# A change to a kernel

A Trainium2 kernel in raw Bass. Each change is traced through the code before it is run; then its result is given, and at the end why.

## The inputs

From the reference program:

~~~python
D_MODEL = 1024
BATCH = 1
SEQ = 512
DEPTH = 2
N_EVEN = (DEPTH + 1) // 2
N_ODD = DEPTH // 2
HG_HEADS = 4
HG_DK = 128
HG_DV = 128
HG_WIDTH = HG_HEADS * HG_DK
HG_CHUNK = 32
CV_CH = D_MODEL - HG_HEADS * HG_DV
CV_K = 31
IN_COLS = 4 * HG_WIDTH + 2 * CV_CH
POOL_WINDOWS = (2, 4, 8, 16)
POOL_GROUPS = len(POOL_WINDOWS)
POOL_CH = D_MODEL // POOL_GROUPS
MEM_LEN = 256
XA_HEADS = 4
XA_DH = D_MODEL // XA_HEADS
D_FF = -(-(8 * D_MODEL) // (3 * 256)) * 256
ALPHA = (2 * DEPTH) ** 0.25
BETA = (8 * DEPTH) ** -0.25
LN_EPS = 1e-5
RMS_EPS = 1e-6
N_A_LAYERS = DEPTH // 2
N_B_LAYERS = DEPTH - N_A_LAYERS
GLA_HEADS = 4
GLA_KEY_DIM = D_MODEL // 2
GLA_VAL_DIM = D_MODEL
GLA_HK = GLA_KEY_DIM // GLA_HEADS
GLA_HV = GLA_VAL_DIM // GLA_HEADS
GLA_GATE_RANK = 16
GLA_GATE_NORM = 16.0
GLA_CHUNK = 64
A_PROJ = 2 * GLA_KEY_DIM + 2 * GLA_VAL_DIM + GLA_GATE_RANK
SWA_HEAD_DIM = 64
SWA_Q_HEADS = D_MODEL // SWA_HEAD_DIM
SWA_GROUP = 8
SWA_KV_HEADS = SWA_Q_HEADS // SWA_GROUP
def setup_inputs(seed=0):
    out = dict(first_inputs(seed))
    for name, value in second_inputs(seed + 1).items():
        if name != "x":
            out[name + "_2"] = value
    return out
def setup_inputs(seed=0):
    import zlib
    import numpy as np
    out = dict(_drawn_inputs(seed))
    spreads = {}
    factors = {'lb_param': 4.502,
     'mem_ln_g': 8.0,
     'mem_ln_b': 3.469,
     'hg_norm_g': 8.0,
     'cv_b': 5.804,
     'cv_ln_g': 8.0,
     'cv_ln_b': 8.0,
     'pool_scale': 6.3,
     'a_onorm_2': 4.872,
     'kv_norm_2': 8.0,
     'b_sinks_2': 35.172,
     'ln_mlp_2': 3.784,
     'ln_final_2': 7.449}
    for name, (base, spread) in spreads.items():
        noise = np.random.default_rng([zlib.crc32(name.encode()), seed]).standard_normal(out[name].shape)
        drawn = base * np.exp(spread * noise) if base else spread * noise
        out[name] = __import__('jax').numpy.asarray(drawn.astype(out[name].dtype))
    for name, factor in factors.items():
        out[name] = (out[name] * factor).astype(out[name].dtype)
    return out
~~~

## The kernel

This version passes the check below. Parts that the changes do not touch are left out, as marked.

~~~python
import math
from contextlib import ExitStack
import numpy as np
import concourse.bass as bass
from concourse import mybir
F32 = mybir.dt.float32
F32R = mybir.dt.float32r
U32 = mybir.dt.uint32
ACT = mybir.ActivationFunctionType
ALU = mybir.AluOpType
AX = mybir.AxisListType
D, T, P = 1024, 512, 128
KT = D // P
TT = T // P
# ... lines 15 to 20 left out
HEADS = 4
# ... lines 22 to 30 left out
UNITS = {}
N_UNITS = 0
for _name, _n in STAGES:
    UNITS[_name] = N_UNITS
# ... lines 35 to 79 left out
def plan_banks():
    used, full = [0] * 8, [0] * 8
    def fill(key, bank, unit=None):
# ... lines 83 to 89 left out
        for key, b, unit in fills:
# ... lines 91 to 103 left out
    def norm(name, has_mean=True):
# ... lines 105 to 107 left out
    def gla():
# ... lines 109 to 120 left out
    def linear_attention(name, filler):
        for h in range(HEADS):
            fill((name, "scores", h), 4)
            fill((name, "kend", h), 5)
            if filler:
                pair(*filler[2 * h])
            if h:
                fill((name, "ssq", h - 1), 6 + h % 2)
            fill((name, "o", h, 0), 6 + h % 2)
            fill((name, "ds", h, 0), 4)
            fill((name, "ds", h, 1), 5)
            if filler:
                pair(*filler[2 * h + 1])
            fill((name, "ds", h, 2), 4)
            fill((name, "ds", h, 3), 5)
        fill((name, "ssq", HEADS - 1), 6)
# ... lines 137 to 215 left out
    pairs("gq", 2), pairs("gk", 2), pairs("gg", 4), pairs("gv", 4)
    gla()
# ... lines 218 to 229 left out
    queries_ahead("sq", swa, SWA_ITEMS + 2)
# ... lines 231 to 236 left out
SUMMED = 2
HG_FILLER = [("mk0", j) for j in range(4)] + [("mv0", j) for j in range(4)]
# ... lines 239 to 260 left out
    def next(self, name, k=1):
        self.n[name] = self.n.get(name, 0) + k
        self.eng.wait_ge(self.sems[name], self.n[name])
    def skip(self, name, k):
        self.n[name] = self.n.get(name, 0) + k
SIGNALS = [
    "x_hi",
# ... lines 268 to 274 stand in the diff
    "xn_ready",
    "memsq_ready", "memz_ready", "memn_ready", "mem_ready",
    "lbd_ready", "lbe_ready",
    "f_ready", "logf_ready", "b_ready",
# ... lines 279 to 289 left out
def build(nc, x, mem, params, consts, table, w_gk2, sinks, w, out):
    scratch = nc.dram_tensor("rel_scratch", [16, 384], F32, kind="Internal").ap()
    with ExitStack() as ctx:
        def sb(stack, name, shape, dt=F32):
            return stack.enter_context(nc.sbuf_tensor(name, shape, dt))
        def new_sem(name):
            return ctx.enter_context(nc.semaphore(name))
# ... lines 297 to 316 left out
        kend_hg = sb(alias, "kend_hg", [P, KT, T])[:, KT // 2:, :]
# ... lines 318 to 321 left out
        ones = sb(ctx, "ones", [P, P])
# ... lines 323 to 326 left out
        sq = sb(ctx, "sq", [P, 2, T])
        mean = sb(ctx, "mean", [P, T])
        rstd = sb(ctx, "rstd", [P, T])
# ... lines 330 to 347 left out
        hb = sb(mixer, "hb", [P, HEADS, T])
        hk = sb(mixer, "hk", [P, HEADS, T])
        hq = sb(mixer, "hq", [P, HEADS, T])
        hv = sb(mixer, "hv", [P, TT, HEADS * P])
        hg = sb(mixer, "hg", [P, HEADS, T])
# ... lines 353 to 355 left out
        heb = sb(mixer, "heb", [P, T])
        henb = sb(mixer, "henb", [P, T])
# ... lines 358 to 361 left out
        keys, values = [mk, mk1], [mv, mv1]
# ... lines 363 to 381 left out
        mh = sb(second, "mh", [P, 2, 2, T])
        kend_gla = sb(alias, "kend_gla", [P, TT, 2 * P])[:, :, :]
# ... lines 384 to 389 left out
        gb = sb(gla_mem, "gb", [P, HEADS, T])
        gk = sb(gla_mem, "gk", [P, HEADS, T])
        gq = sb(gla_mem, "gq", [P, HEADS, T])
        gv = sb(gla_mem, "gv", [P, TT, D])
        geb = sb(gla_mem, "geb", [P, T])
        genb = sb(gla_mem, "genb", [P, T])
# ... lines 396 to 416 left out
        def bank(key):
            return banks[FILL[key][0]]
        def wait_full(eng, key, i=None):
            b, _, _, unit, n, per = FILL[key]
            if unit is None:
                eng.wait_ge(bank_full[b], at(i, per, n))
            else:
                eng.wait_ge(unit_used, at(i, per, unit + 1))
        def wait_free(eng, key, i=None):
# ... lines 426 to 428 left out
        def wait_drained(eng, key, i=None):
            b, n, per = FILL[key][:3]
            eng.wait_ge(bank_free[b], at(i, per, n + 1))
        def free(ins, key):
            ins.then_inc(bank_free[FILL[key][0]], 1)
# ... lines 434 to 463 left out
        def _(pool):
# ... lines 465 to 467 left out
            pool.memset(ones[:, :], 1.0).then_inc(ones_ready, 1)
# ... lines 469 to 496 left out
        def _(pe):
            seen = Seen(pe, sem)
            def mm(dst, a, b, start, stop):
                return pe.matmul(dst, a, b, start=start, stop=stop)
            def mm3(dst, a, b, start, stop):
                mm(dst, a[0], b[0], start, False)
                mm(dst, a[0], b[1], False, False)
                return mm(dst, a[1], b[0], False, stop)
            def full(ins, key):
                b, _, _, unit, _, _ = FILL[key]
                ins.then_inc(bank_full[b] if unit is None else unit_used, 1)
# ... lines 508 to 513 left out
            def feature_unit(stage, j, src=xtile, n=T, ready=None):
# ... lines 515 to 518 left out
                for k in range(KT):
                    if ready:
                        ready(k)
                    for m in range(2):
                        last = mm3(bank((stage, j, m))[:, 0:n], weights(c, k * 256 + m * P, P), src(k), k == 0, k == KT - 1)
                        if k == KT - 1:
                            full(last, (stage, j, m))
            def token_unit(stage, j, src, tiles, n=256):
# ... lines 527 to 529 left out
                each = tiles // per
                for m in range(per):
# ... lines 532 to 538 left out
                    full(last, (stage, j, m))
            def layer_norm_sums(name, x_at, wait_tile, tiles=KT):
                mean_, sq_ = (name, "mean"), (name, "sq")
                seen.next("sq_used", tiles - SUMMED - 1)
                wait_free(pe, mean_)
# ... lines 544 to 559 stand in the diff
                layer_norm_sums(name, xs_at, lambda k: wait_drained(pe, keys_[k]))
# ... lines 561 to 572 stand in the diff
                        a = slice(t * P, (t + 1) * P)
                        mm(bank(tok)[:, t:t + 1], sum_q[:, a], ones[:, 0:1], True, False)
                        for m in range(SUMMED):
                            last = mm(bank(tok)[:, t:t + 1], sq[:, m, a], ones[:, 0:1], False, m == SUMMED - 1)
                    full(last, tok)
            def mem_src(k):
                return memh[:, k, :], meml[:, k, :]
            def filler(stage):
# ... lines 581 to 585 left out
            def linear_attention(name, chunk, kq, kpad, v_at, eb_kend, dv, filler):
                q, k, kend, states = kq[0], kq[1], eb_kend, kq[2]
                cpt = P // chunk
                slots = 8
                w_ = dv * P
                def unit(j):
                    if filler:
                        stage, jj = filler[j]
# ... lines 594 to 597 left out
                def square_sum(h):
# ... lines 599 to 601 left out
                    for d in range(dv):
                        last = mm(bank(key)[:, :], ones[:, :], sq[:, 1 - d, :], d == 0, d == dv - 1)
                    full(last, key)
                def open_head(h):
                    seen.next("kq_ready")
                    wait_free(pe, (name, "scores", h))
                    for t in range(TT):
                        a = slice(t * P, (t + 1) * P)
                        last = mm(bank((name, "scores", h))[:, a], k[:, h, a], q[:, h, a], True, True)
                    full(last, (name, "scores", h))
                    wait_free(pe, (name, "kend", h))
                    for t in range(TT):
                        a = slice(t * P, (t + 1) * P)
                        last = pe.transpose(bank((name, "kend", h))[:, a], kend[:, a], ident[:, :])
                    full(last, (name, "kend", h))
                for h in range(HEADS):
# ... lines 618 to 622 left out
                    wait_drained(pe, (name, "kend", h))
                    for d in range(dv):
                        wait_free(pe, (name, "o", h, d))
                        for t in range(TT):
                            a = slice(t * P, (t + 1) * P)
                            mm(bank((name, "o", h, d))[:, a], v_at(t, h * w_ + d * P, P), sum_x[:, a], t == 0, False)
# ... lines 629 to 637 left out
                    def across_chunks(t):
                        wait_drained(pe, (name, "ds", h, t))
                        for c in range(t * cpt, (t + 1) * cpt):
# ... lines 641 to 643 left out
                            for d in range(dv):
                                s = (c % slots) * w_ + d * P
                                end = c == T // chunk - 1
# ... lines 647 to 712 left out
            def chunks(name, ready):
# ... lines 714 to 731 left out
                def down(tag, c, chunk, i=None):
                    pe.wait_ge(w_lo_ready, at(i, per, c + 1))
                    pe.wait_ge(sem["h_ready"], at(i, 4, 2 * (base + chunk) + 2))
# ... lines 735 to 830 left out
                token_unit("gv", j, xtile, TT)
# ... lines 832 to 862 left out
            def swa(it):
# ... lines 864 to 867 left out
                if it < SWA_ITEMS:
                    hp, nn = it // 2, it % 2
                    if nn == 0:
                        wait_drained(pe, ("sq", hp // 2, 1))
# ... lines 872 to 882 left out
                if it >= 2:
# ... lines 884 to 888 left out
                    for j in range(2):
                        wait_drained(pe, ("swa", "pT", g, j))
                        for n in range(2):
                            blk = 2 * nn + n
                            for kt in range(2):
# ... lines 894 to 896 left out
                                last = mm(bank(key)[64 * j:64 * j + 64, blk * P:(blk + 1) * P], vt[:, v:v + 64],
                                          spT[:, g % 2, j, (2 * n + kt) * P:(2 * n + kt + 1) * P],
                                          kt == 0 or blk == 0, kt == 1)
                    if nn == 1:
                        full(last, key)
                if 1 <= it <= SWA_ITEMS:
                    g = it - 1
                    nn = g % 2
                    for j in range(2):
# ... lines 906 to 908 left out
                        pv = mh[:, g % 2, j, :]
                        for s_ in range(1 if nn == 0 else 0, 4):
                            last = pe.transpose(bank(key)[:, s_ * P:(s_ + 1) * P], pv[:, s_ * P:(s_ + 1) * P], ident[:, :])
                        full(last, key)
            queries_ahead("sq", swa, SWA_ITEMS + 2, tile_ready)
# ... lines 914 to 918 left out
        def _(act):
            seen = Seen(act, sem)
            steps = Tally(act, act_steps)
            def give(ins, name):
                ins.then_inc(sem[name], 1)
            def split_hi(c, i=None, per=0):
                if c >= N_UNITS:
                    return
                act.wait_ge(raw_loaded[c % 2], at(i, 8 * per, 16 * (c // 2 + 1)))
                if c >= 2:
                    act.wait_ge(unit_used, at(i, per, c - 1))
                act.activation(w_hi[:, c % 2, :], w_raw[:, c % 2, :], ACT.Copy).then_inc(w_hi_ready, 1)
            def drain(key, dst, src, func=ACT.Copy, i=None, **kw):
                wait_full(act, key, i)
                free(act.activation(dst, src, func, **kw), key)
            def drain_pair(stage, j, dst, n=T, func=ACT.Copy, **kw):
                for m in range(2):
                    drain((stage, j, m), dst(m), bank((stage, j, m))[:, 0:n], func, **kw)
            def high(k, src, scale=None, dst=None):
                kw = {} if scale is None else {"scale": scale}
                give(act.activation((xh if dst is None else dst)[:, k, :], src, ACT.Copy, **kw), "x_hi")
            def square(k, src):
                if k == 2 or k >= 4:
                    seen.next("sq_used")
                give(act.activation(sq[:, k % 2, :], src, ACT.Square), "sq_ready")
            def inverse_root(dst, name):
                steps.step(act.activation(dst, dst, ACT.Ln))
                steps.wait()
                give(act.activation(dst, dst, ACT.Exp, scale=-0.5), name)
            def mean_stats(name, n, count=T, split=None):
# ... lines 949 to 957 stand in the diff
                wait_drained(act, (name, "sq"))
                inverse_root(rstd[:, :], "rstd_ready")
            def apply_norm(param, l, then, n, stage=None):
                def copy_out(j):
# ... lines 962 to 967 left out
                for k in range(KT):
                    if stage is None:
                        if k == 4:
                            split_hi(n + 1)
                    elif k in (1, 4):
                        copy_out(k // 3)
                        split_hi(n + 2 + k // 3)
                    seen.next("zn_ready")
                    give(act.activation(xs[:, k, :], xs[:, k, :], ACT.Identity, scale=col(f"{param}_g{l}", k),
# ... lines 977 to 987 left out
            def residual(keys, c0, n_units, norm, n=D, first=0):
                for j in range(n_units):
                    if j >= first:
                        split_hi(c0 + j + 1)
                    for m in range(2):
                        k = 2 * j + m
                        wait_drained(act, keys[k])
# ... lines 995 to 1001 left out
            def chunks(name, final_squares=True):
                U, base, gate = UNITS[name], chunk_base[name], gated[name]
                hid, hh = (fh, fhh) if gate else (mh, mhh)
# ... lines 1005 to 1007 left out
                def up(tag, c, chunk, i=None):
                    if not (gate and tag == "first"):
                        split_hi(c + 1, i, per)
                    if gate:
                        for m in range(2):
                            key = (name, tag, "g", m)
                            drain(key, sil[:, m, :], bank(key)[:, :], ACT.Silu, i)
                        split_hi(c + 2, i, per)
                    for m in range(2):
# ... lines 1017 to 1019 left out
                        else:
                            act.wait_ge(sem["hf_ready"], at(i, 4, 2 * (base - 2 * FFN_CHUNKS + chunk) + m + 1))
                            src = hid[:, chunk % 2, m, :]
                        give(act.activation(hh[:, chunk % 2, m, :], src, ACT.Copy), "hh_ready")
                def down(c, i=None):
                    split_hi(c + 1, i, per)
# ... lines 1026 to 1033 left out
                if not gate:
                    up("late", c, 2 * trips + 1)
                    down(c + k_)
                    c += k_ + 1
                down(c)
# ... lines 1039 to 1045 stand in the diff
                    if h:
                        seen.next("kq_ready")
                        wait_full(act, (name, "kend", h - 1))
                    give(act.activation(eb[:, :], b_[:, h, :], ACT.Exp, scale=scale), "eb_ready")
                    give(act.activation(kend[:, :], b_[:, h, :], ACT.Exp, scale=-scale), "eb_ready")
                def unit(j):
                    if filler:
                        stage, jj = filler[j]
                        c = UNITS[stage] + jj
                        split_hi(c + 1)
# ... lines 1056 to 1059 left out
                def finish(h):
                    wait_drained(act, (name, "ssq", h))
                    inverse_root(rstd[:, :], "rstd_ready")
                def outputs(h):
                    for d in range(dv):
# ... lines 1065 to 1070 stand in the diff
                    wait_full(act, key)
                    for c in range(P // chunk):
                        r = slice(c * chunk, (c + 1) * chunk)
                        last = act.activation(kpad[r, :, c * P:(c + 1) * P],
                                              bank(key)[r, :].rearrange("p (t n) -> p t n", t=TT), ACT.Copy)
                    free(last, key)
# ... lines 1077 to 1083 left out
                    if h and filler:
                        outputs(h - 1)
                    unit(2 * h + 1)
                    for d in range(dv):
                        drain((name, "o", h, d), out_tile(h, d), bank((name, "o", h, d))[:, :])
                    for d in range(dv):
                        wait_drained(act, (name, "o", h, d))
                        last = act.activation(sq[:, 1 - d, :], out_tile(h, d), ACT.Square)
                        if d == dv - 1:
                            give(last, "osq_ready")
                    if h and not filler:
# ... lines 1095 to 1105 left out
            def cross_attention(l):
                name = f"xa{l}"
                def step(h):
                    if h < HEADS:
                        seen.next("rowmax_ready")
                        for t in range(TT):
# ... lines 1112 to 1114 left out
                            if t % 2:
                                free(last, key)
# ... lines 1117 to 1121 left out
                    if 1 <= h <= HEADS:
                        key = (name, "pT", h - 1, 0)
                        drain(key, pT[:, (h - 1) % 2, 0, :], bank(key)[:, :])
# ... lines 1125 to 1128 left out
            split_hi(0)
# ... lines 1130 to 1137 left out
            split_hi(U + 1)
            drain_pair("ag0", 0, lambda m: sga[:, m, :], func=ACT.Sigmoid)
            split_hi(U + 2)
            split_hi(U + 3)
            drain_pair("ag1", 0, lambda m: cacc[:, 2 + m, :], func=ACT.Sigmoid)
            act.wait_ge(mem_loaded, 16)
            give(act.activation(mv[:, :], mk[:, :, :].rearrange("p k t -> p (k t)"), ACT.Square), "memsq_ready")
            for j in range(2):
                split_hi(UNITS["f"] + j + 1)
                for m in range(2):
                    key, h = ("f", j, m), 2 * j + m
                    wait_full(act, key)
                    act.activation(hb[:, h, :], bank(key)[:, :], ACT.Sigmoid)
                    free(act.activation(hk[:, h, :], bank(key)[:, :], ACT.Sigmoid, scale=-1.0), key)
            for j in range(2):
                split_hi(UNITS["g"] + j + 1)
                for m in range(2):
                    key = ("g", j, m)
                    wait_full(act, key)
                    give(act.activation(hg[:, 2 * j + m, :], bank(key)[:, :], ACT.Sigmoid), "gate_ready")
            split_hi(UNITS["a1"] + 1)
            act.preload_act_table_set("natural_log_exp_and_others")
# ... lines 1160 to 1182 stand in the diff
            mean_stats("cvn", 512)
            for k in range(4):
                if k == 2:
                    split_hi(UNITS["mixo"] + 1)
                seen.next("zn_ready")
                steps.step(act.activation(cacc[:, k, :], cacc[:, k, :], ACT.Silu, scale=col("cv_g", k), bias=col("cv_lb", k)))
# ... lines 1189 to 1191 left out
            for l in range(2):
# ... lines 1193 to 1196 left out
                queries_ahead(lambda j: j and split_hi(UNITS[f"xq{l}"] + j + 1),
                              lambda j: drain_pair(f"xq{l}", j, lambda m: qf[:, 2 * j + m, :], scale=0.0625),
# ... lines 1199 to 1206 left out
                if l == 0:
                    def pool_input(k):
                        own_xn()
                        give(act.activation(pa[:, k, PAD:], xs[:, k, :], ACT.Copy), "x_hi")
                        if k >= 2 and k % 2 == 0:
                            pooled(k // 2 - 1)
                    def pooled(g):
                        for k in (2 * g, 2 * g + 1):
                            seen.next("pool_ready")
                            high(k, pp[:, k, :])
                            give(act.activation(xs[:, k, :], xs[:, k, :], ACT.Copy, scale=ALPHA), "scaled")
# ... lines 1218 to 1230 left out
            for j in range(2):
                split_hi(UNITS["gq"] + j + 1)
            for h in range(HEADS):
                z = gb[:, h, :]
                wait_drained(act, ("gkz", h))
                t = sq[:, h % 2, :]
# ... lines 1237 to 1240 left out
                steps.step(act.activation(t, t, ACT.Exp, scale=-1.0))
                steps.wait()
                give(act.activation(t, t, ACT.Ln, bias=ones[:, 0:1]), "lsig_ready")
            for j in range(2):
                split_hi(UNITS["gk"] + j + 1)
            for j in range(4):
                split_hi(UNITS["gg"] + j + 1)
                for m in range(2):
                    wait_drained(act, ("gg", j, m))
                    last = act.activation(gg[:, 2 * j + m, :], gg[:, 2 * j + m, :], ACT.Silu)
# ... lines 1251 to 1258 stand in the diff
                    for t in range(2):
                        tt = 2 * m + t
# ... lines 1261 to 1267 stand in the diff
            chunks("mlp0")
            wait_full(act, ("mlp0", "last", "d", KT - 1))
            for k in range(KT):
                high(k, xs[:, k, :], col("kvn", k), yh)
            def drain_bias(m):
                key = ("bias", m)
                drain(key, bias[:, 2 * m:2 * m + 2, :], bank(key)[:, :].rearrange("p (h k) -> p h k", h=2))
# ... lines 1275 to 1281 left out
            split_hi(UNITS["sk"] + 1)
# ... lines 1283 to 1285 left out
            split_hi(UNITS["sv"] + 1)
# ... lines 1287 to 1289 left out
            for t in range(TT):
                last = act.activation(vt[:, t * P:(t + 1) * P], bank(key)[:, t * P:(t + 1) * P], ACT.Copy, scale=rtok[:, t:t + 1])
            free(last, key)
            def swa(it):
                if it < SWA_ITEMS:
                    hp, nn = it // 2, it % 2
                    for j in range(2):
                        seen.next("rowmax_ready")
                        for n in range(2):
                            lo = P if 2 * nn + n == 0 else 0
                            s_ = mh[:, it % 2, j, n * 256 + lo:(n + 1) * 256]
# ... lines 1301 to 1310 left out
                if 1 <= it <= SWA_ITEMS:
                    g = it - 1
                    lo = P if g % 2 == 0 else 0
                    for j in range(2):
                        key = ("swa", "pT", g, j)
                        drain(key, spT[:, g % 2, j, lo:T], bank(key)[:, lo:T])
            queries_ahead(lambda j: split_hi(UNITS["sq"] + j + 1), lambda j: None, swa, SWA_ITEMS + 2)
# ... lines 1318 to 1323 left out
        def _(dve):
# ... lines 1325 to 1327 left out
            def give(ins, name):
                ins.then_inc(sem[name], 1)
                made[name] = made.get(name, 0) + 1
# ... lines 1331 to 1344 left out
            def add_to_sums(k, has_mean, x_at, tiles=KT):
                if k == 0 or k >= tiles - SUMMED:
                    return
                seen.next("sq_ready", 2 if k == 1 else 1)
                if has_mean:
                    if k > 1:
                        dve.wait_ge(dve_steps, sum_step[0])
                    sum_step[0] = steps.step(dve.tensor_tensor(sum_x[:, :], x_at(0) if k == 1 else sum_x[:, :], x_at(k), ALU.add))
                if k > 1:
                    own("sq_used")
                give(dve.tensor_tensor(sum_q[:, :], sq[:, 0, :] if k == 1 else sum_q[:, :], sq[:, k % 2, :], ALU.add), "sq_used")
                if k == tiles - SUMMED - 1:
                    seen.skip("sq_ready", SUMMED)
            sum_step = [0]
            def xs_at(k):
                return xs[:, k, :]
            def residual(keys, c0, n_units, has_mean, alpha=None, first=0):
                for j in range(n_units):
                    if first <= j < n_units - 1:
                        split_lo(c0 + j + 1)
                    for m in range(2):
                        k = 2 * j + m
                        add(k, keys[k], alpha)
# ... lines 1368 to 1376 stand in the diff
                    free(dve.tensor_tensor(xs[:, k, :], xs[:, k, :], bank(key)[:, :], ALU.add), key)
                else:
                    free(dve.scalar_tensor_tensor(xs[:, k, :], xs[:, k, :], alpha, bank(key)[:, :], ALU.mult, ALU.add), key)
# ... lines 1380 to 1386 stand in the diff
                give(dve.tensor_scalar(r, r, 0.0, LN_EPS, ALU.max, ALU.add), "var_ready")
            def mean_square(key, n):
                wait_full(dve, key)
                free(dve.tensor_scalar(rstd[:, :], bank(key)[:, :], 1.0 / n, RMS_EPS, ALU.mult, ALU.add), key)
            def token_rstd(name):
                key = (name, "tok")
                wait_full(dve, key)
                free(dve.tensor_scalar(rtok[:, :], bank(key)[:, 0:TT], 1.0 / D, RMS_EPS, ALU.mult, ALU.add), key)
                wait_drained(dve, key)
                give(dve.tensor_copy(rtok[:, :], rtok[:, :]), "tok_ready")
            def normalise(name, n, x_at, tiles, then, unit=None, stage=None):
# ... lines 1398 to 1404 stand in the diff
                    centre(k)
                if stage:
                    split_lo(unit + 1)
                seen.next("rstd_ready")
                for k in range(tiles):
# ... lines 1410 to 1412 left out
                    give(dve.tensor_tensor(x_at(k), x_at(k), rstd[:, :], ALU.mult), "zn_ready")
                    if k + 4 < tiles:
# ... lines 1415 to 1417 left out
                then(tiles - 1)
# ... lines 1419 to 1430 left out
            def chunks(name, has_mean):
                U, base, gate = UNITS[name], chunk_base[name], gated[name]
                hid, hh, hl = (fh, fhh, fhl) if gate else (mh, mhh, mhl)
# ... lines 1434 to 1436 left out
                def up(tag, c, chunk, i=None):
# ... lines 1438 to 1443 left out
                    for m in range(2):
                        key = (name, tag, "u", m)
                        wait_full(dve, key, i)
                        if gate:
                            wait_drained(dve, (name, tag, "g", m), i)
                            free(dve.tensor_tensor(hid[:, m, :], sil[:, m, :], bank(key)[:, :], ALU.mult), key)
                        else:
                            free(dve.tensor_tensor(hid[:, chunk % 2, m, :], bank(key)[:, :], rstd[:, :], ALU.mult), key)
                    if not gate:
                        for m in range(2):
                            h = hid[:, chunk % 2, m, :]
                            wait_drained(dve, (name, tag, "u", m), i)
                            dve.scalar_tensor_tensor(h, h, 0.0, h, ALU.max, ALU.mult).then_inc(sem["hf_ready"], 1)
                    for m in range(2):
                        h = hid[:, m, :] if gate else hid[:, chunk % 2, m, :]
                        dve.wait_ge(sem["hh_ready"], at(i, 4, 2 * (base + chunk) + m + 1))
                        dve.tensor_tensor(hl[:, chunk % 2, m, :], h, hh[:, chunk % 2, m, :].bitcast(F32), ALU.subtract)\
# ... lines 1461 to 1478 left out
                keys = last_down_keys(name)
# ... lines 1480 to 1483 left out
            def conv_taps(pair):
                done = [0, 0]
                for j in range(TAPS):
                    for m in range(2):
# ... lines 1488 to 1492 left out
                        else:
                            dve.wait_ge(dve_steps, done[m])
                            ins = dve.scalar_tensor_tensor(a, u, wj, a, ALU.mult, ALU.add)
# ... lines 1496 to 1501 left out
            def taps(n):
                for _ in range(n):
                    if next(conv["it"], 0) == 0:
                        return
            def linear_attention(name, chunk, q, k, b_, eb, kend, mask, states, dv, out_tile, gate_at, gain_at, filler, after_first=None):
# ... lines 1507 to 1509 left out
                w_ = dv * P
                def prepare(h):
                    dec = hdec[:, h % 2, 0:nch]
                    seen.next("eb_ready", 2)
                    dve.tensor_tensor(q[:, h, :], q[:, h, :], eb[:, :], ALU.mult)
                    steps.step(dve.tensor_copy(dec, eb[:, :].rearrange("p (c t) -> p c t", t=chunk)[:, :, chunk - 1]))
                    steps.step(dve.tensor_tensor(k[:, h, :], k[:, h, :], kend[:, :], ALU.mult))
                    steps.wait()
                    give(dve.tensor_tensor(kend[:, :].rearrange("p (c t) -> p c t", t=chunk),
                                           k[:, h, :].rearrange("p (c t) -> p c t", t=chunk),
                                           dec.unsqueeze(2).broadcast_to([P, nch, chunk]), ALU.mult), "kq_ready")
                def unit(j):
                    if filler:
                        stage, jj = filler[j]
                        split_lo(UNITS[stage] + jj + 1)
                def state_steps(h, t):
# ... lines 1526 to 1529 left out
                    for c in range(n):
# ... lines 1531 to 1537 left out
                        else:
                            ins = dve.scalar_tensor_tensor(to, states[:, (i % slots) * w_:(i % slots + 1) * w_],
                                                           dec[:, i:i + 1], src, ALU.mult, ALU.add)
                        if c == n - 1:
                            free(ins, key)
# ... lines 1543 to 1546 left out
                def normed(h):
                    seen.next("rstd_ready")
                    for d in range(dv):
                        o = out_tile(h, d)
                        steps.step(dve.tensor_tensor(o, o, rstd[:, :], ALU.mult))
                        steps.wait()
                        give(dve.scalar_tensor_tensor(o, o, gain_at(h, d), gate_at(h, d), ALU.mult, ALU.mult), "y_ready")
                def outputs(h):
                    for d in range(dv):
                        give(rest(dv * h + d, out_tile(h, d)), "tile_ready")
# ... lines 1557 to 1559 left out
                for h in range(HEADS):
                    key = (name, "scores", h)
                    wait_full(dve, key)
                    free(dve.copy_predicated(sum_x[:, :].rearrange("p (t s) -> p t s", t=TT),
                                             mask.bitcast(U32).unsqueeze(1).broadcast_to([P, TT, P]),
                                             bank(key)[:, :].rearrange("p (t s) -> p t s", t=TT)), key)
                    unit(2 * h)
# ... lines 1567 to 1573 stand in the diff
                    state_steps(h, 1)
                    if h and filler:
                        outputs(h - 1)
                    if not filler:
# ... lines 1578 to 1580 left out
                            prepare(h + 1)
                        if h:
                            normed(h - 1)
                            outputs(h - 1)
# ... lines 1585 to 1595 stand in the diff
                outputs(HEADS - 1)
            def queries_ahead(split, drain_unit, step, steps):
                for j in range(4):
                    split(j)
# ... lines 1600 to 1604 left out
            def cross_attention(l):
                name = f"xa{l}"
                def step(h):
# ... lines 1608 to 1627 left out
                    if h >= 2:
                        for d in range(2):
                            key = (name, "o", h - 2, d)
                            wait_full(dve, key)
                            free(rest(2 * (h - 2) + d, bank(key)[:, :]), key)
                    if 1 <= h <= HEADS:
                        key = (name, "pT", h - 1, 1)
                        wait_full(dve, key)
                        free(dve.tensor_copy(pT[:, (h - 1) % 2, 1, :], bank(key)[:, :]), key)
# ... lines 1637 to 1661 left out
            def conv_input(stage, gates, src):
                for m in range(2):
# ... lines 1664 to 1666 left out
                    free(dve.tensor_tensor(cu[:, m, TAPS - 1:], src[:, m, :], bank(key)[:, :], ALU.mult), key)
# ... lines 1668 to 1674 left out
            taps(10)
            for j in range(2):
                split_lo(UNITS["f"] + j + 1)
                taps(9)
                for m in range(2):
# ... lines 1680 to 1682 left out
                    give(dve.tensor_scalar(hb[:, h, :], hb[:, h, :], lb1[:, h:h + 1], lb0[:, h:h + 1], ALU.mult, ALU.add), "f_ready")
            for j in range(2):
                split_lo(UNITS["g"] + j + 1)
                taps(9)
                for m in range(2):
# ... lines 1688 to 1690 left out
                    free(dve.tensor_tensor(hg[:, h, :], hg[:, h, :], bank(key)[:, :], ALU.mult), key)
            split_lo(UNITS["a1"] + 1)
            variance("memn", D, MEM)
            taps(99)
            own("conv_ready")
            conv_input("a1", "ag1", cacc[:, 2:4, :])
# ... lines 1697 to 1708 stand in the diff
            dve.memset(sum_x[:, :], 0.0)
            dve.wait_ge(scan32_loaded, 16)
            for h in range(HEADS):
                seen.next("logf_ready")
# ... lines 1713 to 1718 stand in the diff
            def clear_kpad():
                taps(8)
                wait_full(dve, ("v", 1, 1))
                give(dve.memset(kend_hg, 0.0), "kpad_ready")
            linear_attention("hg", 32, hq, hk, hb, heb, henb, hmask[:, :], hs, 1, lambda h, d: hq[:, h, :],
                             lambda h, d: hg[:, h, :], lambda h, d: col("hg_g", h), HG_FILLER, clear_kpad)
            own("conv_ready")
            for k in range(4):
                add_to_sums(k, True, lambda k: cacc[:, k, :], 4)
            normalise("cvn", 512, lambda k: cacc[:, k, :], 4, lambda k: give(rest(4 + k, cacc[:, k, :]), "tile_ready"), UNITS["mixo"])
            residual(pair_keys("mixo"), UNITS["mixo"], 4, True, ALPHA, first=1)
            for l in range(2):
                stage = FILLER[f"mixn{l}"]
                normalise(f"mixn{l}", D, xs_at, KT, rest_of_xs, UNITS[stage], stage)
# ... lines 1733 to 1735 left out
                normalise(f"xan{l}", D, xs_at, KT, rest_of_xs, UNITS[stage or f"ffn{l}"], stage)
                chunks(f"ffn{l}", True)
                if l == 0:
# ... lines 1739 to 1768 left out
                    normalise("ffnn0", D, xs_at, KT, pool, UNITS[FILLER["ffnn0"]], FILLER["ffnn0"])
                    pooled(3)
                    keys = [("pool", 0, m) for m in range(KT)]
                    for k in range(KT):
                        seen.next("scaled")
                        wait_full(dve, keys[k])
# ... lines 1775 to 1909 left out
def pack_weights(i):
# ... lines 1911 to 1916 left out
    ab, gla, kv = i["ab_w_in"][0], i["a_w_in_2"][0], i["w_kv_2"]
# ... lines 1918 to 1982 left out
~~~

## The check

Each version is built for the chip and then run in the instruction-level simulator with its race detector on. The run must end, and the outputs must be finite and agree with the reference within bounds. A version can fail by a data race, a semaphore race, a deadlock, NaN or inf, wrong values, a read of memory that it has not written, or a refusal by the build. The simulator fills memory that was never written with NaN and refuses most reads of bytes that still belong to an earlier tile.

## Change 1, to the kernel above

~~~diff
--- before.py
+++ after.py
@@ -268,7 +268,7 @@
     "tile_ready",
     "sq_ready",
     "sq_used",
-    "msq_ready",
+    "mean_ready",
     "var_ready",
     "rstd_ready",
     "zn_ready",
@@ -544,16 +544,17 @@
                 mm(bank(mean_)[:, :], ones[:, :], sum_x[:, :], True, False)
                 wait_free(pe, sq_)
                 mm(bank(sq_)[:, :], ones[:, :], sum_q[:, :], True, False)
+                for k in range(tiles - SUMMED, tiles):
+                    wait_tile(k)
+                    last = mm(bank(mean_)[:, :], ones[:, :], x_at(k), False, k == tiles - 1)
+                full(last, mean_)
+                squares_of_last(sq_, tiles)
+            def squares_of_last(key, tiles=KT):
                 seen.skip("sq_ready", tiles - SUMMED)
                 for k in range(tiles - SUMMED, tiles):
-                    end = k == tiles - 1
-                    wait_tile(k)
-                    last = mm(bank(mean_)[:, :], ones[:, :], x_at(k), False, end)
-                    if end:
-                        full(last, mean_)
                     seen.next("sq_ready")
-                    last = mm(bank(sq_)[:, :], ones[:, :], sq[:, k % 2, :], False, end)
-                full(last, sq_)
+                    last = mm(bank(key)[:, :], ones[:, :], sq[:, k % 2, :], False, k == tiles - 1)
+                full(last, key)
             def xs_at(k):
                 return xs[:, k, :]
             def residual_norm(name, keys_):
@@ -561,12 +562,9 @@
             def rms_norm_sums(name, token_major=False):
                 key, tok = (name, "sq"), (name, "tok")
                 seen.next("sq_used", KT - SUMMED - 1)
-                seen.next("sq_ready", KT)
                 wait_free(pe, key)
                 mm(bank(key)[:, :], ones[:, :], sum_q[:, :], True, False)
-                for m in range(SUMMED):
-                    last = mm(bank(key)[:, :], ones[:, :], sq[:, m, :], False, m == SUMMED - 1)
-                full(last, key)
+                squares_of_last(key)
                 if token_major:
                     wait_free(pe, tok)
                     for t in range(TT):
@@ -949,9 +947,9 @@
                 if split:
                     split_hi(split)
                 key = (name, "mean")
-                drain(key, mean[:, 0:count], bank(key)[:, 0:count], scale=1.0 / n)
-                wait_drained(act, key)
-                give(act.activation(rstd[:, 0:count], mean[:, 0:count], ACT.Square), "msq_ready")
+                wait_full(act, key)
+                give(act.activation(mean[:, 0:count], bank(key)[:, 0:count], ACT.Copy, scale=1.0 / n), "mean_ready")
+                free(act.activation(rstd[:, 0:count], bank(key)[:, 0:count], ACT.Square, scale=1.0 / n), key)
                 seen.next("var_ready")
                 inverse_root(rstd[:, 0:count], "rstd_ready")
             def rms_stats(name):
@@ -1039,7 +1037,7 @@
                 for k in range(KT):
                     wait_drained(act, (name, "last", "d", k))
                     square(k, xs[:, k, :])
-            def linear_attention(name, chunk, b_, eb, kend, kpad, scale, dv, out_tile, filler):
+            def linear_attention(name, chunk, b_, eb, kend, kpad, scale, dv, out_tile, filler, last_values):
                 def prepare(h):
                     if h == 0:
                         seen.next("b_ready", HEADS)
@@ -1065,6 +1063,7 @@
                         seen.next("y_ready")
                         high(dv * h + d, out_tile(h, d))
                 prepare(0)
+                last_values()
                 seen.next("kpad_ready")
                 for h in range(HEADS):
                     key = (name, "kend", h)
@@ -1160,23 +1159,26 @@
             mean_stats("memn", D, MEM)
             split_hi(UNITS["q"] + 1)
             drain_pair("q", 0, lambda m: hq[:, m, :])
+            split_hi(UNITS["q"] + 2)
             for k in range(KT):
                 seen.next("memz_ready") if k == 0 else None
                 last = act.activation(mk[:, k, :], mk[:, k, :], ACT.Identity, scale=col("mem_g", k), bias=col("mem_b", k))
             steps.step(last)
             steps.wait()
             give(act.activation(memh[:, :, :].rearrange("p k t -> p (k t)"), mk[:, :, :].rearrange("p k t -> p (k t)"), ACT.Copy), "memn_ready")
-            split_hi(UNITS["q"] + 2)
             drain_pair("q", 1, lambda m: hq[:, 2 + m, :])
             seen.next("f_ready", HEADS)
             for h in range(HEADS):
                 give(act.activation(hb[:, h, :], hb[:, h, :], ACT.Ln), "logf_ready")
-            for j in range(2):
-                split_hi(UNITS["v"] + j + 1)
+            def values_out(j):
                 for m in range(2):
                     key = ("v", j, m)
                     drain(key, hv[:, 2 * m:2 * m + 2, j * 256:(j + 1) * 256], bank(key)[:, :].rearrange("p (t n) -> p t n", t=2))
-            linear_attention("hg", 32, hb, heb, henb, kend_hg, 1.0, 1, lambda h, d: hq[:, h, :], HG_FILLER)
+            split_hi(UNITS["v"] + 1)
+            values_out(0)
+            split_hi(UNITS["v"] + 2)
+            linear_attention("hg", 32, hb, heb, henb, kend_hg, 1.0, 1, lambda h, d: hq[:, h, :], HG_FILLER,
+                             lambda: values_out(1))
             for k in range(4):
                 seen.next("conv_ready")
                 square(k, cacc[:, k, :])
@@ -1251,8 +1253,7 @@
             give(last, "gate_ready")
             act.preload_act_table_set("natural_log_exp_and_others")
             seen.next("rtok_ready")
-            for j in range(4):
-                split_hi(UNITS["gv"] + j + 1)
+            def gated_values_out(j):
                 for m in range(2):
                     key = ("gv", j, m)
                     wait_full(act, key)
@@ -1261,7 +1262,12 @@
                         last = act.activation(gv[:, tt, j * 256:(j + 1) * 256], bank(key)[:, t * 256:(t + 1) * 256], ACT.Copy,
                                               scale=rtok[:, tt:tt + 1])
                     free(last, key)
-            linear_attention("gla", 64, gb, geb, genb, kend_gla, 1.0 / 16.0, 2, lambda h, d: mh[:, h % 2, d, :], None)
+            for j in range(3):
+                split_hi(UNITS["gv"] + j + 1)
+                gated_values_out(j)
+            split_hi(UNITS["gv"] + 4)
+            linear_attention("gla", 64, gb, geb, genb, kend_gla, 1.0 / 16.0, 2, lambda h, d: mh[:, h % 2, d, :], None,
+                             lambda: gated_values_out(3))
             residual(pair_keys("go"), UNITS["go"], 4, None)
             late_high("mlp2", 0, ("go", 3, 1))
             rms_stats("r1")
@@ -1368,9 +1374,10 @@
                         sums_behind(k, keys, has_mean)
                 split_lo(c0 + n_units)
             def sums_behind(k, keys, has_mean):
-                if 2 <= k < KT - SUMMED + 1:
-                    wait_drained(dve, keys[k - 1])
-                    add_to_sums(k - 1, has_mean, xs_at)
+                for j in (k - 1, k) if k == KT - SUMMED - 1 else (k - 1,):
+                    if 1 <= j < KT - SUMMED:
+                        wait_drained(dve, keys[j])
+                        add_to_sums(j, has_mean, xs_at)
             def add(k, key, alpha=None, i=None):
                 wait_full(dve, key, i)
                 if alpha is None:
@@ -1380,7 +1387,7 @@
             def variance(name, n, count=T):
                 key = (name, "sq")
                 wait_full(dve, key)
-                seen.next("msq_ready")
+                wait_drained(dve, (name, "mean"))
                 r = rstd[:, 0:count]
                 free(dve.scalar_tensor_tensor(r, bank(key)[:, 0:count], 1.0 / n, r, ALU.mult, ALU.subtract), key)
                 wait_drained(dve, key)
@@ -1398,7 +1405,7 @@
                 centred = {}
                 def centre(k):
                     centred[k] = steps.step(dve.tensor_tensor(x_at(k), x_at(k), mean[:, :], ALU.subtract))
-                wait_drained(dve, (name, "mean"))
+                seen.next("mean_ready")
                 centre(0)
                 variance(name, n)
                 for k in range(1, 4):
@@ -1567,7 +1574,7 @@
                     taps(2)
                     if h:
                         mean_square((name, "ssq", h - 1), w_)
-                    taps(3)
+                    taps(2)
                     state_steps(h, 0)
                     if h and filler:
                         normed(h - 1)
@@ -1585,11 +1592,10 @@
                         continue
                     if h + 1 < HEADS:
                         prepare(h + 1)
-                    taps(1)
                     state_steps(h, 2)
                     state_steps(h, 3)
                     unit(2 * h + 1)
-                    taps(4)
+                    taps(3)
                 taps(99)
                 mean_square((name, "ssq", HEADS - 1), w_)
                 normed(HEADS - 1)
@@ -1697,12 +1703,12 @@
             conv["it"] = conv_taps(1)
             split_lo(UNITS["q"] + 1)
             seen.next("rstd_ready")
-            wait_drained(dve, ("memn", "mean"))
+            seen.next("mean_ready")
             steps.step(dve.tensor_tensor(mk[:, :, :], mk[:, :, :], mean[:, 0:MEM].unsqueeze(1).broadcast_to([P, KT, MEM]), ALU.subtract))
             steps.wait()
             give(dve.tensor_tensor(mk[:, :, :], mk[:, :, :], rstd[:, 0:MEM].unsqueeze(1).broadcast_to([P, KT, MEM]), ALU.mult), "memz_ready")
             split_lo(UNITS["q"] + 2)
-            taps(8)
+            taps(12)
             seen.next("memn_ready")
             give(dve.tensor_tensor(meml[:, :, :], mk[:, :, :], memh[:, :, :].bitcast(F32), ALU.subtract), "mem_ready")
             split_lo(UNITS["v"] + 1)
@@ -1713,6 +1719,7 @@
                 give(dve.tensor_tensor_scan(hb[:, h, :], sum_q[:, :], hb[:, h, :], 0.0, ALU.mult, ALU.add), "b_ready")
             taps(4)
             split_lo(UNITS["v"] + 2)
+            taps(6)
             for j in range(2):
                 wait_drained(dve, ("q", j, 1))
             dve.wait_ge(hmask_loaded, 16)
~~~

### Trace

1. The hunks in order.
 - SIGNALS: `msq_ready` becomes `mean_ready`.
 - PE `layer_norm_sums`: all mean matmuls first, then `squares_of_last`; banks of (name,"mean") and (name,"sq"), semaphore `sq_ready`.
 - PE `rms_norm_sums`: one wait of KT is replaced by `squares_of_last(key)`.
 - ACT `mean_stats`: `mean` and `rstd` are both written from the PSUM bank; `mean_ready` on the first, bank free on the second.
 - ACT `linear_attention`: new argument `last_values`, called after `prepare(0)`.
 - ACT, hg: `split_hi(UNITS["q"] + 2)` earlier; `values_out(1)` passed in.
 - ACT, gla: `gated_values_out(3)` passed in.
 - DVE `sums_behind`: new loop over j.
 - DVE `variance`, `normalise`, memn: waits exchanged.
 - DVE `taps` counts: 3 to 2, 1 dropped, 4 to 3, 8 to 12, and a new 6.

2. PE `squares_of_last`, KT = 8, SUMMED = 2. `seen.skip("sq_ready", tiles - SUMMED)` moves the count by 6, then two `seen.next` wait for 7 and 8 of this norm. These are ACT's squares of k = 6 and 7, in `sq[:, 0]` and `sq[:, 1]`. For cvn, tiles = 4: skip 2, then 3 and 4. Does the RMS form still order the token matmuls, which read `sq[:, m, a]`? They follow both waits on PE, so yes. The stop flag falls on k = tiles - 1 in both uses. This closes.

3. Could mean and sq share a bank, so that ACT reads one while PE writes the other? `wait_free(pe, sq_)` precedes the end of the mean group, so a shared bank would have to be free before the mean is even full. The two keys are open together and use whole 512-column banks, so they are different banks. Closed by that line.

4. `mean_stats`: `wait_full(act, key)`, then Copy with `scale=1.0 / n` to `mean`, then Square with the same scale to `rstd`. The Trainium skill's ScalarE page gives func(scale * in + bias), so Square yields the mean squared. PSUM is a legal ACT source.
 DVE reads `mean` after `seen.next("mean_ready")`, the first instruction. It reads `rstd` in `variance` after `wait_drained(dve, (name, "mean"))`, whose increment is on the Square itself. Both reads have their producer's semaphore. One give pairs with one `next` for memn, cvn and the other printed norms. This closes.

5. `split_hi(UNITS["q"] + 2)` needs `unit_used` at q + 1, which means q unit 0 has been used. `drain_pair("q", 0, ...)` on the line before waited for that same count. It adds no new dependence on DVE's `memz_ready`; it only runs sooner. This closes.

6. `values_out(1)` after `prepare(0)`. `prepare(0)` waits for `b_ready` 4 times. DVE's scans need `logf_ready`, given earlier on ACT, and `split_lo(UNITS["v"] + 1)`, whose `split_hi` precedes `values_out(0)`. DVE's later `split_lo(UNITS["v"] + 2)` is fed by `split_hi(UNITS["v"] + 2)`, issued before `prepare(0)`. No cycle shows.
 Who orders PE's read of `hv`? Before, `kq_ready` carried it, because `eb_ready` came after the drain. Now it does not. The o matmuls with `v_at(...)` follow `wait_drained(pe, (name, "kend", h))`, and the kend drain is an ACT instruction after `last_values()` in a strict FIFO queue, so `hv` is written by then. `kend_hg` is cleared after `wait_full(dve, ("v", 1, 1))`. hg closes.
 For gla the same kend wait covers `gv`. The DVE lines before gla are left out, so whether `geb` overlaps anything still in use is not shown.

7. The `taps` changes only move iterations of a generator that `taps(99)` finishes; `cu` and `cacc` keep their semaphores. No fault is seen here.

8. `sums_behind`. The lines are:
 `for j in (k - 1, k) if k == KT - SUMMED - 1 else (k - 1,):`
 `if 1 <= j < KT - SUMMED:`
 KT - SUMMED = 6, so the special k is 5. Residual calls it right after `add(k, keys[k], alpha)`, for k = 2 * j + m over 0..7. By hand:
 - k = 0: j = -1, nothing. k = 1: j = 0, nothing.
 - k = 2, 3, 4: j = 1, 2, 3.
 - k = 5: j = 4, then j = 5.
 - k = 6: j = 5, and 1 <= 5 < 6 holds, so tile 5 is taken a second time.
 - k = 7: j = 6, nothing.
 The old test `2 <= k < KT - SUMMED + 1` took j = 1..5 once each.

9. Does `add_to_sums` turn away a repeat? Its guard is `if k == 0 or k >= tiles - SUMMED: return`; 5 passes it. Then `seen.next("sq_ready", 2 if k == 1 else 1)` runs. The count within one norm on DVE: tile 1 gives 2, tiles 2 to 5 give 3, 4, 5, 6. On tile 5 `if k == tiles - SUMMED - 1: seen.skip("sq_ready", SUMMED)` makes it 8. The repeat at k = 6 then waits for 9.

10. Can `sq_ready` reach that? The first such residual is "mixo", after cvn. cvn adds 4 on both sides: DVE takes 2 at k = 1 and skips 2, while ACT gives four squares. So DVE waits for 4 + 9 = 13. ACT in its own residual waits `wait_drained(act, keys[k])` before each tile's square. At that moment DVE has done `add` for k = 0..6 and stands before `add(7, ...)`, so key 7 is not drained. ACT can give at most tiles 0..6, count 4 + 7 = 11. Even the eighth square would make only 12. The thirteenth belongs to the next norm, behind this one.

11. Is the repeat reached at all? At k = 5 the real sum of tile 5 needs square(5). That square waits for its third `sq_used`, given by tile 3's sum, and for key 5, drained by `add(5)`. Both hold, as does `sq_ready` 4 + 6 = 10. So DVE passes k = 5, does `add(6)`, then stops. PE sits in `layer_norm_sums` waiting for key 7 to drain, and ACT waits for the same key. All three are stuck.

12. Ranking. The repeated tile 5 is certain on every schedule and met at the first residual, "mixo". It blocks DVE before the doubled sum could yield a wrong value. The other hunks show no fault in the printed lines up to there. The forecast is a hang: DVE waits for a `sq_ready` count that ACT can give only after DVE continues.

Verdict before the run: it deadlocks (chance of passing: 3 in 100).

### Result

The version deadlocked.

~~~text
DeadlockException: Deadlock detected!
simulate(): machine quiescent with 17 timeline(s) still parked — deadlock:
  Core 0: ACT waits for DVE, DVE waits for ACT.
  The program has branches, so an instruction said to be still to come may never run.
  Core 0: ACT is stuck at I-8106 (EventSemaphore, just before kernel.py:941): bank_free3 (Sem176) is 11 and must be >= 12. DVE I-10330 (TensorScalarPtr, kernel.py:1386) would add 1, but comes 3 instructions after I-10325, where DVE is stuck; 47 more instructions would add to it.
  Core 0: DVE is stuck at I-10325 (EventSemaphore, just before kernel.py:1358): sq_ready (Sem102) is 11 and must be >= 13. ACT I-8107 (Activation, kernel.py:941) would add 1, but comes 1 instruction after I-8106, where ACT is stuck; 80 more instructions would add to it.
  Core 0: PL is stuck at I-116 (EventSemaphore, just before kernel.py:483): unit_used (Sem164) is 24 and must be >= 115. PE I-1794 (Matmult, kernel.py:500) would add 1, but comes 51 instructions after I-1739, where PE is stuck; 85 more instructions would add to it.
  Core 0: PE is stuck at I-1739 (Matmult, kernel.py:500): bank_free3 (Sem176) is 11 and must be >= 12. ACT I-8145 (Activation, kernel.py:931) would add 1, but comes 22 instructions after I-8106, where ACT is stuck; 47 more instructions would add to it.
  Core 0: SP is stuck at I-12811 (
~~~

## Trying a fix

Steps 8 to 10 found this. DVE I-10325 waits for `sq_ready` 13, the repeat of tile 5 at k = 6, while ACT's count stands at 11. ACT I-8106 waits for `bank_free3` 12, which DVE's key 7 add, I-10330, would give. The SP line is cut. Only the repeated visit must go.

~~~diff
--- before.py
+++ after.py
@@ -1376,5 +1376,5 @@
             def sums_behind(k, keys, has_mean):
                 for j in (k - 1, k) if k == KT - SUMMED - 1 else (k - 1,):
-                    if 1 <= j < KT - SUMMED:
+                    if 1 <= j < KT - SUMMED and k < KT - SUMMED:
                         wait_drained(dve, keys[j])
                         add_to_sums(j, has_mean, xs_at)
~~~

Now k = 2, 3 and 4 take tiles 1, 2 and 3, k = 5 takes tiles 4 and 5, and k = 6 and 7 take none. The count ends at 4 + 8 = 12 after "mixo", level with ACT. Square 5 needs only tile 3's `sq_used` and the drained key 5, so the early sum can be met. The remaining risk is a later fault this hang hid, such as the delayed value drains in gla or a left-out caller; it seems modest. Chance of passing: 86 in 100.

The patched version passed the check.

The run ends in a pass, so with tile 5's repeat gone DVE's `sq_ready` counts can be met; the patched version was not run on a chip. The patch cures the fault and gives up nothing: tile 5 is still summed early, at k = 5. That I-10330 is the key 7 add is likely, since the message names no key. The run did not test the moved value drains or the left-out callers alone. The loop's tuple of tiles could be mended instead.

## Why change 1 failed

The deciding rule, from the code, is that each tile is summed once per norm: `add_to_sums` advances the `sq_ready` count on every call that gets past its guard, and the guard turns away only tile 0 and the last two. The earlier kernel's `2 <= k < KT - SUMMED + 1` ensured that rule. A chip would hang too (not run): the engines synchronise only through these semaphores, and the count cannot be met.

The trace in hindsight. Steps 8 to 11 decided it and hold. The message settles that ACT and DVE block each other and that PE is held on the same `bank_free3` count as ACT; that this is key 7 is likely. Step 6 left the buffers before gla to left-out lines, and the deadlock message says nothing on them. The trace named no second fault. Its closings on the `mean_ready` exchange and the moved value drains agree with the patched version, which keeps those lines and passed; that bears them out for the simulator only.

To carry over. When a lagging loop is changed to take one item early, list the items for each trip to the end and check that the later trip no longer takes it. Then recount any semaphore wait or skip that the repeated call would advance.
